# Expert-gather pipeline: ring slots rebalanced between the U and V rows, V gathers and weighted sums delayed by a few slots, and the query and coefficient steps moved within each turn

A Trainium2 kernel in raw Bass, reviewed for correctness before it was run.

## The reference

~~~python
import math
import jax, jax.numpy as jnp
from jax import lax
import numpy as np
D_MODEL = 1024
BATCH = 1
SEQ = 256
DEPTH = 2
BLOCK = 128
MLA_HEADS = 8
MLA_NOPE = 64
MLA_ROPE = 32
MLA_V = 64
MLA_Q_RANK = 256
MLA_KV_RANK = 128
ROPE_BASE = 10000.0
CONV_CH = 256
CONV_GROUPS = 4
CONV_WIDTH = 31
SWA_HEADS = 4
SWA_KV_HEADS = 2
SWA_HEAD_DIM = 64
WINDOW = 128
MLA_OUT = MLA_HEADS * MLA_V
SWA_OUT = SWA_HEADS * SWA_HEAD_DIM
D_MIX = MLA_OUT + CONV_CH + SWA_OUT
IN_SPLITS = (MLA_Q_RANK, MLA_KV_RANK, MLA_ROPE, 2 * CONV_CH,
             SWA_HEADS * SWA_HEAD_DIM, SWA_KV_HEADS * SWA_HEAD_DIM, SWA_KV_HEADS * SWA_HEAD_DIM)
D_IN = 256 + 128 + 32 + 512 + 256 + 128 + 128
N_SUBKEYS = 128
N_EXPERTS = N_SUBKEYS * N_SUBKEYS
PEER_HEADS = 8
PEER_QDIM = 256
PEER_TOPK = 16
DN_ALPHA = (2 * DEPTH) ** 0.25
DN_BETA = (8 * DEPTH) ** -0.25
EPS = 1e-6
ADA_SCALE = 0.1
kernel_name = "hybrid_mla_conformer_swa_peer_deepnorm"
def layer_norm(x, g, b):
    xf = x.astype(jnp.float32)
    mu = jnp.mean(xf, axis=-1, keepdims=True)
    var = jnp.mean(jnp.square(xf - mu), axis=-1, keepdims=True)
    return ((xf - mu) * lax.rsqrt(var + EPS)).astype(x.dtype) * g + b
def rms_norm(x, g):
    xf = x.astype(jnp.float32)
    return (xf * lax.rsqrt(jnp.mean(xf * xf, axis=-1, keepdims=True) + EPS)).astype(x.dtype) * g
def rope_tables(seq, dim, dtype):
    inv = 1.0 / (ROPE_BASE ** (jnp.arange(0, dim, 2, dtype=jnp.float32) / dim))
    ang = jnp.arange(seq, dtype=jnp.float32)[:, None] * inv[None, :]
    return jnp.cos(ang).astype(dtype), jnp.sin(ang).astype(dtype)
def apply_rope(t, cos, sin):
    half = t.shape[-1] // 2
    t1, t2 = t[..., :half], t[..., half:]
    return jnp.concatenate([t1 * cos - t2 * sin, t1 * sin + t2 * cos], axis=-1)
def mla_attention(c_q, c_kv, k_rope, g_q, w_uq, g_kv, w_ukv, cos, sin):
    B, S, _ = c_q.shape
    q = (rms_norm(c_q, g_q) @ w_uq).reshape(B, S, MLA_HEADS, MLA_NOPE + MLA_ROPE)
    q_nope = q[..., :MLA_NOPE]
    q_rope = apply_rope(q[..., MLA_NOPE:], cos[:, None, :], sin[:, None, :])
    k_rope = apply_rope(k_rope, cos, sin)
    kv = (rms_norm(c_kv, g_kv) @ w_ukv).reshape(B, S, MLA_HEADS, MLA_NOPE + MLA_V)
    k_nope, v = kv[..., :MLA_NOPE], kv[..., MLA_NOPE:]
    scale = (MLA_NOPE + MLA_ROPE) ** -0.5
    nb = S // BLOCK
    qn_b = q_nope.reshape(B, nb, BLOCK, MLA_HEADS, MLA_NOPE).transpose(1, 0, 2, 3, 4)
    qr_b = q_rope.reshape(B, nb, BLOCK, MLA_HEADS, MLA_ROPE).transpose(1, 0, 2, 3, 4)
    kpos = jnp.arange(S)
    def one_block(args):
        qn, qr, n = args
        s = (jnp.einsum('bqhd,bkhd->bhqk', qn, k_nope)
             + jnp.einsum('bqhr,bkr->bhqk', qr, k_rope)).astype(jnp.float32) * scale
        qpos = n * BLOCK + jnp.arange(BLOCK)
        s = jnp.where(kpos[None, :] <= qpos[:, None], s, -jnp.inf)
        p = jax.nn.softmax(s, axis=-1).astype(v.dtype)
        return jnp.einsum('bhqk,bkhd->bqhd', p, v)
    out = lax.map(one_block, (qn_b, qr_b, jnp.arange(nb)))
    return out.transpose(1, 0, 2, 3, 4).reshape(B, S, MLA_OUT)
def conformer_conv(u, w_dw, b_dw, g_ln, b_ln, w_pw, b_pw):
    a, gate = jnp.split(u, 2, axis=-1)
    h = a * jax.nn.sigmoid(gate)
    h = lax.conv_general_dilated(h, w_dw[:, None, :], window_strides=(1,),
                                 padding=[(CONV_WIDTH - 1, 0)],
                                 dimension_numbers=('NWC', 'WIO', 'NWC'),
                                 feature_group_count=CONV_CH) + b_dw
    h = jax.nn.silu(layer_norm(h, g_ln, b_ln))
    return h @ w_pw + b_pw
def swa_attention(q, k, v, sinks):
    B, S, _ = q.shape
    nb = S // BLOCK
    G = SWA_HEADS // SWA_KV_HEADS
    q = q.reshape(B, nb, BLOCK, SWA_KV_HEADS, G, SWA_HEAD_DIM)
    k = k.reshape(B, nb, BLOCK, SWA_KV_HEADS, SWA_HEAD_DIM)
    v = v.reshape(B, nb, BLOCK, SWA_KV_HEADS, SWA_HEAD_DIM)
    def with_prev(t):
        prev = jnp.pad(t, ((0, 0), (1, 0), (0, 0), (0, 0), (0, 0)))[:, :-1]
        return jnp.concatenate([prev, t], axis=2)
    kb, vb = with_prev(k), with_prev(v)
    s = jnp.einsum('bnqhgd,bnkhd->bnhgqk', q, kb).astype(jnp.float32) * (SWA_HEAD_DIM ** -0.5)
    i = jnp.arange(BLOCK)[:, None]
    j = jnp.arange(2 * BLOCK)[None, :]
    rel = i + BLOCK - j
    band = (rel >= 0) & (rel < WINDOW)
    valid = (jnp.arange(nb)[:, None, None] > 0) | (j >= BLOCK)[None]
    mask = band[None] & valid
    s = jnp.where(mask[None, :, None, None], s, -jnp.inf)
    sink = sinks.astype(jnp.float32).reshape(SWA_KV_HEADS, G)[None, None, :, :, None, None]
    m = jnp.maximum(jnp.max(s, axis=-1, keepdims=True), sink)
    p = jnp.exp(s - m)
    p = (p / (jnp.sum(p, axis=-1, keepdims=True) + jnp.exp(sink - m))).astype(vb.dtype)
    o = jnp.einsum('bnhgqk,bnkhd->bnqhgd', p, vb)
    return o.reshape(B, S, SWA_OUT)
def peer(h, w_pq, sub_keys, u_tab, v_tab):
    B, S, D = h.shape
    q = (h @ w_pq).reshape(B, S, PEER_HEADS, 2, PEER_QDIM // 2)
    sc = jnp.einsum('bshpd,hpnd->bshpn', q, sub_keys).astype(jnp.float32)
    s1, i1 = lax.top_k(sc[..., 0, :], PEER_TOPK)
    s2, i2 = lax.top_k(sc[..., 1, :], PEER_TOPK)
    cand = (s1[..., :, None] + s2[..., None, :]).reshape(B, S, PEER_HEADS, PEER_TOPK * PEER_TOPK)
    cidx = (i1[..., :, None] * N_SUBKEYS + i2[..., None, :]).reshape(B, S, PEER_HEADS, PEER_TOPK * PEER_TOPK)
    top_s, pos = lax.top_k(cand, PEER_TOPK)
    eidx = jnp.take_along_axis(cidx, pos, axis=-1)
    gate = jax.nn.softmax(top_s, axis=-1).astype(h.dtype)
    nb = S // BLOCK
    HK = PEER_HEADS * PEER_TOPK
    hb = h.reshape(B, nb, BLOCK, D).transpose(1, 0, 2, 3)
    eb = eidx.reshape(B, nb, BLOCK, HK).transpose(1, 0, 2, 3)
    gb = gate.reshape(B, nb, BLOCK, HK).transpose(1, 0, 2, 3)
    def one_block(args):
        xb, e, g = args
        a = jax.nn.gelu(jnp.einsum('bqd,bqkd->bqk', xb, u_tab[e]), approximate=False)
        return jnp.einsum('bqk,bqkd->bqd', g * a, v_tab[e])
    out = lax.map(one_block, (hb, eb, gb))
    return out.transpose(1, 0, 2, 3).reshape(B, S, D)
def setup_inputs(seed: int = 0) -> dict:
    key = jax.random.key(seed)
    ks = jax.random.split(key, 32)
    f32 = jnp.float32
    L, D = DEPTH, D_MODEL
    def nrm(k, shape, scale):
        return jax.random.normal(k, shape, f32) * scale
    def gain(k, shape):
        return 1.0 + 0.02 * jax.random.normal(k, shape, f32)
    return {
        "x": nrm(ks[0], (BATCH, SEQ, D), 1.0),
        "c": nrm(ks[1], (BATCH, D), 1.0),
        "w_ada": nrm(ks[2], (L, D, 6 * D), ADA_SCALE * D ** -0.5),
        "b_ada": nrm(ks[3], (L, 6 * D), 0.02),
        "w_in": nrm(ks[4], (L, D, D_IN), D ** -0.5),
        "g_q": gain(ks[5], (L, MLA_Q_RANK)),
        "w_uq": nrm(ks[6], (L, MLA_Q_RANK, MLA_HEADS * (MLA_NOPE + MLA_ROPE)), MLA_Q_RANK ** -0.5),
        "g_kv": gain(ks[7], (L, MLA_KV_RANK)),
        "w_ukv": nrm(ks[8], (L, MLA_KV_RANK, MLA_HEADS * (MLA_NOPE + MLA_V)), MLA_KV_RANK ** -0.5),
        "w_dw": nrm(ks[9], (L, CONV_WIDTH, CONV_CH), CONV_WIDTH ** -0.5),
        "b_dw": nrm(ks[10], (L, CONV_CH), 0.02),
        "g_conv": gain(ks[11], (L, CONV_CH)),
        "b_conv": nrm(ks[12], (L, CONV_CH), 0.02),
        "w_pw": nrm(ks[13], (L, CONV_CH, CONV_CH), CONV_CH ** -0.5),
        "b_pw": nrm(ks[14], (L, CONV_CH), 0.02),
        "sinks": nrm(ks[15], (L, SWA_HEADS), 1.0),
        "w_o": nrm(ks[16], (L, D_MIX, D), DN_BETA * D_MIX ** -0.5),
        "g_ln1": gain(ks[17], (L, D)),
        "b_ln1": nrm(ks[18], (L, D), 0.02),
        "w_pq": nrm(ks[19], (L, D, PEER_HEADS * PEER_QDIM), D ** -0.5),
        "sub_keys": nrm(ks[20], (L, PEER_HEADS, 2, N_SUBKEYS, PEER_QDIM // 2), (PEER_QDIM // 2) ** -0.5),
        "u_tab": nrm(ks[21], (L, N_EXPERTS, D), D ** -0.5),
        "v_tab": nrm(ks[22], (L, N_EXPERTS, D), DN_BETA),
        "g_ln2": gain(ks[23], (L, D)),
        "b_ln2": nrm(ks[24], (L, D), 0.02),
    }
def reference(x, c, w_ada, b_ada, w_in, g_q, w_uq, g_kv, w_ukv, w_dw, b_dw, g_conv, b_conv,
              w_pw, b_pw, sinks, w_o, g_ln1, b_ln1, w_pq, sub_keys, u_tab, v_tab, g_ln2, b_ln2):
    B, S, _ = x.shape
    cos, sin = rope_tables(S, MLA_ROPE, x.dtype)
    cs = jax.nn.silu(c)
    offsets = [int(o) for o in np.cumsum(IN_SPLITS)[:-1]]
    for l in range(DEPTH):
        mod = cs @ w_ada[l] + b_ada[l]
        sh1, sc1, gt1, sh2, sc2, gt2 = [m[:, None, :] for m in jnp.split(mod, 6, axis=-1)]
        h = x * (1.0 + sc1) + sh1
        proj = h @ w_in[l]
        c_q, c_kv, k_r, conv_u, q_s, k_s, v_s = jnp.split(proj, offsets, axis=-1)
        o_mla = mla_attention(c_q, c_kv, k_r, g_q[l], w_uq[l], g_kv[l], w_ukv[l], cos, sin)
        o_conv = conformer_conv(conv_u, w_dw[l], b_dw[l], g_conv[l], b_conv[l], w_pw[l], b_pw[l])
        o_swa = swa_attention(q_s, k_s, v_s, sinks[l])
        mix = jnp.concatenate([o_mla, o_conv, o_swa], axis=-1) @ w_o[l]
        x = layer_norm(DN_ALPHA * x + (1.0 + gt1) * mix, g_ln1[l], b_ln1[l])
        h = x * (1.0 + sc2) + sh2
        y = peer(h, w_pq[l], sub_keys[l], u_tab[l], v_tab[l])
        x = layer_norm(DN_ALPHA * x + (1.0 + gt2) * y, g_ln2[l], b_ln2[l])
    return x
_drawn_inputs = setup_inputs
def setup_inputs(seed=0):
    import zlib
    import numpy as np
    out = dict(_drawn_inputs(seed))
    spreads = {}
    factors = {'g_q': 4.278, 'g_kv': 3.329, 'g_conv': 2.699, 'b_conv': 3.123, 'sinks': 5.752}
    for name, (base, spread) in spreads.items():
        noise = np.random.default_rng([zlib.crc32(name.encode()), seed]).standard_normal(out[name].shape)
        drawn = base * np.exp(spread * noise) if base else spread * noise
        out[name] = __import__('jax').numpy.asarray(drawn.astype(out[name].dtype))
    for name, factor in factors.items():
        out[name] = (out[name] * factor).astype(out[name].dtype)
    return out
~~~

## The kernel before

This version passed the check below.

Parts that the change does not touch are left out, as marked.

~~~python
import concourse.bass as bass
from concourse import mybir
from concourse.alu_op_type import AluOpType as ALU
from contextlib import ExitStack
F32 = mybir.dt.float32
U32 = mybir.dt.uint32
ACT = mybir.ActivationFunctionType
AX = mybir.AxisListType
P = 128
LAYERS = 2
D = 1024
SEQ = 256
TB = SEQ // P
KC = D // P
Q_RANK, KV_RANK, ROPE, CONV, TAPS = 256, 128, 32, 256, 31
MH, NOPE, MV = 8, 64, 64
QK = NOPE + ROPE
SH, SKV, SD = 4, 2, 64
AH = MH + SH
O_CQ, O_CKV, O_KR, O_CONV = 0, 256, 384, 416
O_QS, O_KS, O_VS = 928, 1184, 1312
D_IN = 1440
PROJ_N = D_IN // 3
CC = CONV // P
PAD = TAPS - 1
PH, PK, TOPK, NSUB = 8, 128, 16, 128
NEXP = NSUB * NSUB
ALPHA = float((2 * LAYERS) ** 0.25)
EPS = 1e-6
MLA_SCALE = float(QK) ** -0.5
SWA_SCALE = float(SD) ** -0.5
LOWEST = -3.0e38
MASKED = -1.0e30
SH1, SC1, GT1, SH2, SC2, GT2 = range(6)
G_LN1, B_LN1, G_LN2, B_LN2 = range(4)
RECTS = [(0, 1, 16), (1, 1, 8), (2, 2, 5), (4, 4, 3), (8, 8, 1)]
NCAND = sum(na * nb for _, na, nb in RECTS)
TOKS = P // TOPK
RUNS = P // TOKS
QUAD = 32
PER_QUAD = QUAD // TOKS
C_ID = 0
C_FULL = C_ID + P
C_BAND = C_FULL + 2 * P
C_COS = C_BAND + 2 * P
C_SIN = C_COS + TB * ROPE // 2
C_IOTA = C_SIN + TB * ROPE // 2
C_ONES = C_IOTA + NCAND
C_LOW = C_ONES + P
C_HIGH = C_LOW + TOKS
C_COLUMN = C_HIGH + RUNS
C_PICKROW = C_COLUMN + PER_QUAD * QUAD
C_END = C_PICKROW + 1
Z_IDX, Z_COEF = 448, 448 + RUNS
BLOCKS = LAYERS * TB
TURNS = BLOCKS * PH
UR = 4
VR = 8
PICK_PARTS = 8
SMALL_LOADS = 11
ADA_N = 512
ADA_CHUNKS = 6 * D // ADA_N
ADA_C = ADA_N // P
COLS_B = 6 * KC
WIN_SLOTS = 5
WO_SLOTS = 4
WO_ORDER = (0, 1, 2, 3, 6, 7, 4, 5)
DIAGS = 12
DIAG_STEP = 6
CONV_STEPS = CC * TAPS
BASE = (-140, 0, PH * TOPK, 2 * PH * TOPK)
LAST_SLOT = TURNS * TOPK
def head_of(g):
    o = g % PH
    return o if g // PH % TB == 0 else PH - 1 - o
def wpq_loads():
    held, user, loads = {}, {}, []
    for g in range(TURNS):
        what = (g // (PH * TB), head_of(g))
        b = what[1] % 2
        if held.get(b) != what:
            loads.append((g, what[0], what[1], user.get(b)))
            held[b] = what
        user[b] = g
    return loads
def wpq_count(g):
    b = head_of(g) % 2
    return sum(1 for load in wpq_loads() if load[2] % 2 == b and load[0] <= g)
def ada_slot(l, c):
    if l:
        return 85 + 4.2 * c if c < 10 else (214, 225)[c - 10]
    return BASE[0] + (0, 1, 2, 3, 28.5, 33.5, 42.25, 49.5, 51.5, 56)[c] if c < 10 else (-12, 2)[c - 10]
SK_SLOT = {0: 75, 2: 79}
BACK_X = {0: 118, 1: 82, 2: 82, 3: 82}
def gate_slot(m):
    return (m + 1) * PH * TOPK - (1 if m < BLOCKS - 1 else 20)
def bank_uses():
    uses = []
    def use(fill, take, *names):
        uses.extend((fill, take, name) for name in names)
    for l in range(LAYERS):
        for c in range(ADA_CHUNKS):
            at = ada_slot(l, c)
            use(at, at + 0.75, ("ad", l, c))
            use(at + 1.25, at + 2, ("as", l, c))
    for m in range(BLOCKS):
        l, t = divmod(m, TB)
        sk = SK_SLOT.get(m)
        for fill, take, names in (
                (5, 6, "xa"), (6, 7, "xb"), (8, 23, "p0 p1 p2"), (24, 24.5, "ra rb" if l else ""), (25, 26, "sq sk"),
                (27, 28, "cn"), (28, 29, "glu" if t else "glu wd"), (30, 30.5, "q0 q1"), (31, 32, "kv0 kv1"),
                (31, 44, "cv"), (36, 36.5, "hq0 hq1"), (37, 38, "hk0 hk1"), (39, 40, "s0 s1"),
                (41, 42, "s2 s3" if t else "s2"), (43, 44, "s4 s5" if t else ""), (45, 45.5, "cr"), (46, 47, "pw"),
                (48, 49, "pt0 pt1 pt2"), (50, 51, "pt3 pt4 pt5" if t else ""), (53, 54, "o0 o1"), (55, 56, "ot0 ot1"),
                (57, 58, "g0 g1"), (59, 74, "w0 w1"), (77, 78, "na nb"),
                (sk, (sk or 0) + 0.5, "" if t else "sk0 sk1 sk2"), ((sk or 0) + 1, (sk or 0) + 1.5, "" if t else "sk3"),
                (BACK_X[m], BACK_X[m] + 1, "rc rd")):
            use(BASE[m] + (fill or 0), BASE[m] + take, *((name, m) for name in names.split()))
        use(gate_slot(m), gate_slot(m) + 1, ("l0", m), ("l1", m))
    until, count, places = [-1000.0] * 3, [0] * 3, {}
    for fill, take, name in sorted(uses, key=lambda u: u[0]):
        bank = min(range(3), key=lambda b: until[b])
        assert until[bank] <= fill, name
        places[name] = (bank, count[bank])
        until[bank], count[bank] = take, count[bank] + 1
    return places
def in_slot_order(*jobs):
    ahead = [[next(job), n, job] for n, job in enumerate(jobs)]
    def upto(slot):
        while ahead:
            first = min(ahead, key=lambda a: (a[0], a[1]))
# ... lines 132 to 135 left out
            except StopIteration:
                ahead.remove(first)
    return upto
class Chain:
    def __init__(self, eng, sem):
# ... lines 141 to 147 left out
def build(nc, x, c, w_ada, b_ada, w_in, g_q, w_uq, g_kv, w_ukv, w_dw, b_dw, g_conv, b_conv, w_pw,
          b_pw, sinks, w_o, g_ln1, b_ln1, w_pq, sub_keys, u_tab, v_tab, g_ln2, b_ln2, consts, out):
    ctx = ExitStack()
    with ctx:
        def sb(name, shape, dt=F32):
            return ctx.enter_context(nc.sbuf_tensor(name, shape, dt))
        cst = sb("cst", [P, C_END])
        ring = sb("ring", [P, UR + VR, D])
        xs = sb("xs", [P, TB, D])
        h = sb("h", [P, D])
        hT = sb("hT", [P, KC, SEQ])
        wpq = sb("wpq", [P, 2, KC * 2 * PK])
        skT = sb("skT", [P, 2 * PH, NSUB])
        wo = sb("wo", [P, WO_SLOTS * D])
        win = sb("win", [P, WIN_SLOTS * D_IN])
# ... lines 163 to 258 left out
        hnT = view(win, 6784, CC, P)
        sk_raw = view(win, 0, 2 * PH, PK)
        last_rows = view(win, 0, 2, D)
        S = view(rows3, 0, AH, 2 * P)
# ... lines 263 to 266 left out
        eq = view(junk, 0, TOPK // 2, NCAND)
        ring_all = ring[:, :, :].rearrange("p s n -> p (s n)")
        half_n = KC // 2 * ADA_N
        ada_places = [view(ring_all, b * half_n, KC // 2, ADA_N) for b in range(6)] + \
# ... lines 271 to 278 left out
        def bank(name, n=512):
            return ctx.enter_context(nc.psum_tensor(name, [P, n], F32))
        Y = [bank("y0"), bank("y1")]
        HP = bank("hp", D)
        Q_BANK = bank("qb")
        SHARED = [bank(f"m{i}") for i in range(3)]
# ... lines 285 to 296 left out
        XN_ORDER = [(1, 0), (1, 1), (2, 0), (1, 2), (2, 1), (1, 3), (2, 2), (2, 3)]
# ... lines 298 to 306 left out
        s = {n: ctx.enter_context(nc.semaphore(n)) for n in names}
        u_in = [ctx.enter_context(nc.semaphore(f"u_in{i}")) for i in range(UR)]
        v_in = [ctx.enter_context(nc.semaphore(f"v_in{i}")) for i in range(VR)]
# ... lines 310 to 322 left out
        def _(sp):
# ... lines 324 to 338 left out
            def output_weights(m, slot, after):
# ... lines 340 to 343 left out
                for j in range(WO_SLOTS, KC):
                    yield BASE[m] + 60 + 2 * (j - WO_SLOTS)
                    sp.wait_ge(s["wo_used"], WO_SLOTS * m + j - WO_SLOTS + 1)
                    wo_load(m, j)
# ... lines 348 to 360 left out
            def startup():
                yield BASE[0]
                sp.dma_start(cst[:, :], consts).then_inc(s["consts_in"], 16)
                sp.dma_start(ccol[:, :], c.rearrange("b (k p) -> p (b k)", p=P), allow_slow_non_contiguous=True).then_inc(s["c_in"], 16)
# ... lines 365 to 381 left out
                for k in range(5, 7):
                    full(sp, ("ad", 0, k - 4))
                    ada_load(0, k)
                yield BASE[0] + 25
                for hd in range(2):
                    wpq_load(0, hd)
                for k in range(7, 10):
                    yield ada_slot(0, k - 3) + 0.5
                    full(sp, ("ad", 0, k - 3))
                    ada_load(0, k)
                yield BASE[0] + 77
                full(sp, ("w1", 0))
                ada_load(0, 10)
# ... lines 395 to 397 left out
            def first_keys():
                yield BASE[0] + 54.5
                full(sp, ("o1", 0))
                sp.dma_start(sk_raw, sub_keys[0].rearrange("h q n d -> n (h q) d")).then_inc(s["skr_in"], 16)
            def input_weights(m, slot, after):
                yield slot
                full(sp, after)
                for k in range(WIN_SLOTS):
                    win_load(m, k)
                for k in range(WIN_SLOTS, KC):
                    yield BASE[m] + 9 + 2 * (k - WIN_SLOTS)
                    sp.wait_ge(s["win_used"], 3 * m + k - WIN_SLOTS + 1)
                    win_load(m, k)
            def second_layer():
                yield 77
                full(sp, ("w1", 1))
                ada_load(1, 0)
                taken(sp, ("w1", 1))
                small_load(1)
                for k in range(1, 10):
                    yield ada_slot(1, k - 1) + 1
                    full(sp, ("ad", 1, k - 1))
                    ada_load(1, k)
                yield BASE[2] + 54.5
                full(sp, ("o1", 2))
                sp.dma_start(sk_raw, sub_keys[1].rearrange("h q n d -> n (h q) d")).then_inc(s["skr_in"], 16)
                for k in range(10, ADA_CHUNKS):
                    yield BASE[2] + 77 if k == 10 else ada_slot(1, k - 1) + 1
                    full(sp, ("w1", 2) if k == 10 else ("ad", 1, k - 1))
                    ada_load(1, k)
                yield BASE[3] + 90
                full(sp, ("pw", 3))
                for j, w in enumerate((g_ln2, b_ln2)):
                    sp.dma_start(last_rows[:, j, :], w[1:2, :].to_broadcast([P, D])).then_inc(s["ln_in"], 16)
            def query_weights():
                for g, l, hd, last in wpq_loads():
                    if last is not None:
                        yield TOPK * (last - 3) + 13
                        sp.wait_ge(s["q_made"], last + 1)
                        wpq_load(l, hd)
            def stores():
                for t in range(TB):
                    yield LAST_SLOT if t else (BLOCKS - 1) * P + 10
                    sp.wait_ge(s["out_ready"], t + 1)
                    sp.dma_start(out[0, t * P:(t + 1) * P, :], xs[:, t, :]).then_inc(s["out_stored"], 16)
            upto = in_slot_order(startup(), output_weights(0, BASE[0] + 20, ("ad", 0, 3)), first_keys(),
                                 input_weights(1, -62, ("sk3", 0)), query_weights(),
                                 output_weights(1, 30, ("ad", 0, 11)), second_layer(),
                                 input_weights(2, BASE[2] - 20, ("pw", 1)),
                                 output_weights(2, BASE[2] + 33, ("ad", 1, 9)),
                                 input_weights(3, BASE[3] - 20, ("sk3", 2)),
                                 output_weights(3, BASE[3] + 30, ("ad", 1, ADA_CHUNKS - 1)), stores())
            upto(LAST_SLOT)
            sp.wait_ge(s["out_stored"], 16 * TB)
        @block.gpsimd
        def _(pool):
            def gather_u(g, k):
                n = g * TOPK + k
                if k == 0:
                    pool.wait_ge(s["idx_ready"], g + 1)
                if n >= UR:
                    pool.wait_ge(s["u_used"], n - UR + 1)
                nc.gpsimd.indirect_dma_start(
                    out=ring[:, n % UR, :], out_offset=None, in_=u_flat,
                    in_offset=bass.IndirectOffsetOnAxis(ap=uidx[:, g % 2, k:k + 1], axis=0)
                ).then_inc(u_in[n % UR], 16)
            def gather_v(g, k):
                n = g * TOPK + k
                if k == 0:
                    pool.wait_ge(s["vidx_ready"], g + 1)
                if n >= VR:
                    pool.wait_ge(s["v_used"], n - VR + 1)
                nc.gpsimd.indirect_dma_start(
                    out=ring[:, UR + n % VR, :], out_offset=None, in_=v_flat,
                    in_offset=bass.IndirectOffsetOnAxis(ap=vidx[:, g % 3, run_of(k):run_of(k) + 1], axis=0)
                ).then_inc(v_in[n % VR], 16)
            full(pool, ("ad", 0, 9))
            for i in range(-1, TURNS):
                for k in range(TOPK):
                    if i + 1 < TURNS:
                        gather_u(i + 1, k)
                    if i >= 0:
                        gather_v(i, k)
        @block.scalar
        def _(act):
            copy = nc.scalar.copy
            f = nc.scalar.activation
            chain = Chain(act, s["act_chain"])
            def normalise(to, src, st):
                chain(f(st[:, 2:3], st[:, 0:1], ACT.Sqrt))
                chain.sync()
                chain(f(st[:, 3:4], st[:, 1:2], ACT.Copy, scale=st[:, 2:3]))
                chain.sync()
                return f(to, src, ACT.Identity, scale=st[:, 2:3], bias=st[:, 3:4])
            def modulation(l):
                for k in range(ADA_CHUNKS):
                    yield ada_slot(l, k) + 0.75
                    if k:
                        full(act, ("as", l, k - 1))
                    bank = full(act, ("ad", l, k))
                    copy(rowbuf[:, :], bank[:, :]).then_inc(out_of(("ad", l, k)), 1)
            def second_norm(m, b):
                t = m % TB
                last = m == BLOCKS - 1
                if not last:
                    yield b
                    act.wait_ge(s["y_made"], m + 1)
                    copy(h[:, 0:512], Y[0][:, :])
                    copy(h[:, 512:D], Y[1][:, :]).then_inc(s["y_out"], 1)
                yield gate_slot(m) + 1
                for n in range(2):
                    bank = full(act, (f"l{n}", m))
                    copy(grow[:, n * 512:(n + 1) * 512], bank[:, :]).then_inc(out_of((f"l{n}", m)), 1)
                yield b + 4
                act.wait_ge(s["ln_stats"], xn_count(2, m))
                normalise(xs[:, t, :], xs[:, t, :], stat[:, 14:18]).then_inc(s["xn_out"], 1)
            def mixing(m, b):
                l, t = divmod(m, TB)
                cut = slice(t * P, (t + 1) * P)
                for half, name in enumerate(("xa", "xb")):
# ... lines 518 to 677 left out
                    bank = full(act, (name, m))
                    copy(xs[:, t, n * 512:(n + 1) * 512], bank[:, :]).then_inc(out_of((name, m)), 1)
            def keys_out(m, b):
                for n in range(4):
                    if n % 3 == 0:
                        yield b + SK_SLOT[m] + (1.5 if n else 0.5)
                    bank = full(act, (f"sk{n}", m))
                    copy(skT[:, 4 * n:4 * n + 4, :], rows(bank, P, 4)).then_inc(out_of((f"sk{n}", m)), 1)
            def query_out(g):
                act.wait_ge(s["q_made"], g + 1)
                copy(qrow[:, :], Q_BANK[:, 0:2 * PK]).then_inc(s["q_out"], 1)
            def turned_query_out(g):
                act.wait_ge(s["qT_made"], g + 1)
                copy(qT2[:, :, :], rows(Q_BANK[:, 2 * P:4 * P], P, 2)).then_inc(s["qT_out"], 1)
            def scores_out(g):
                act.wait_ge(s["s_made"], g + 1)
                if g >= 2:
                    act.wait_ge(s["idx_ready"], g - 1)
                copy(sc[:, g % 2, :, :], rows(Q_BANK[:, 0:2 * P], P, 2)).then_inc(s["s_out"], 1)
            def gate_exp(g):
                j = g % 2
                act.wait_ge(s["picks_ready"], g + 1)
                f(gexp[:, j, :], best[:, j, :], ACT.Exp, bias=nbest[:, j:j + 1],
                  accum_out=gsum[:, j:j + 1]).then_inc(s["gate_out"], 1)
            def gelu(g):
                act.wait_ge(s["u_used"], (g + 1) * TOPK)
                f(gel[:, g % 2, :], dots[:, g % 2, :], ACT.Gelu).then_inc(s["gelu_out"], 1)
            act.wait_ge(s["c_in"], 16)
            f(ccol[:, :], ccol[:, :], ACT.Silu).then_inc(s["cs_ready"], 1)
            act.wait_ge(s["cols_made"], 1)
            nb, nl = LAYERS * COLS_B, 4 * LAYERS * KC
            copy(colT[:, 0:nb], Y[0][:, 0:nb])
            copy(colT[:, nb:nb + nl], Y[1][:, 0:nl]).then_inc(s["cols_out"], 1)
            upto = in_slot_order(modulation(0), mixing(0, BASE[0]), mixing(1, BASE[1]), modulation(1),
                                 second_norm(0, BASE[2]), mixing(2, BASE[2]), second_norm(1, BASE[3]), mixing(3, BASE[3]),
                                 second_norm(2, (BLOCKS - 1) * P), second_norm(3, LAST_SLOT))
            for i in range(-3, TURNS):
                for k in range(TOPK):
                    upto(i * TOPK + k)
                    if k == 6 and 0 <= i + 2 < TURNS:
                        gate_exp(i + 2)
                    if i + 3 < TURNS:
                        if k == 8:
                            query_out(i + 3)
                        if k == 10:
                            turned_query_out(i + 3)
                        if k == 12:
                            scores_out(i + 3)
                    if k == 15 and 0 <= i + 1 < TURNS:
                        gelu(i + 1)
            upto(LAST_SLOT + P)
        @block.vector
        def _(dve):
            v = nc.vector
            chain = Chain(dve, s["dve_chain"])
            def statistics(src, n, st, at, done):
                parts = max(1, n // 512)
                for q in range(parts):
                    cut = slice(q * (n // parts), (q + 1) * (n // parts))
                    chain(v.bn_stats(st[:, 6 * q:6 * q + 6], src[:, cut]))
                chain.sync()
                chain(v.bn_aggr(st[:, at - 2:at], st[:, 0:6 * parts]))
                chain.sync()
                chain(v.tensor_scalar(st[:, at - 1:at], st[:, at - 1:at], EPS, None, ALU.add))
                chain(v.tensor_scalar(st[:, at + 1:at + 2], st[:, at - 2:at - 1], -1.0, None, ALU.mult))
                chain.sync()
                v.reciprocal(st[:, at:at + 1], st[:, at - 1:at]).then_inc(done, 1)
            def modulation(l):
                def fold(scale, shift, gain, offset):
                    scale = modc[:, l, scale * KC:(scale + 1) * KC]
                    shift = modc[:, l, shift * KC:(shift + 1) * KC]
                    chain.sync()
                    chain(v.scalar_tensor_tensor(lift[:, :], scale, 1.0, offset, ALU.add, ALU.mult))
                    chain.sync()
                    chain(v.tensor_tensor(shift, shift, lift[:, :], ALU.add))
                    chain(v.scalar_tensor_tensor(scale, scale, 1.0, gain, ALU.add, ALU.mult))
                for k in range(ADA_CHUNKS):
                    yield ada_slot(l, k) + 2.0
                    bank = full(dve, ("as", l, k))
                    lo, hi = k * ADA_C, (k + 1) * ADA_C
                    chain(v.tensor_tensor(modc[:, l, lo:hi], bank[:, 0:ADA_C],
                                          colT[:, l * COLS_B + lo:l * COLS_B + hi], ALU.add))
# ... lines 760 to 769 left out
                    if k in (3, 5, 9, 11):
                        chain.sync()
                        dve.sem_inc(s["cols_ready"], 1)
            def second_norm(m, b):
                l, t = divmod(m, TB)
                xt, ht = xs[:, t, :], h[:, :]
                yield b + 1
                taken(dve, ("l1", m))
                if m < BLOCKS - 1:
                    dve.wait_ge(s["y_out"], m + 1)
                    chain(v.scalar_tensor_tensor(ht, grow, 1.0, ht, ALU.add, ALU.mult))
# ... lines 781 to 800 left out
            def mixing(m, b):
                l, t = divmod(m, TB)
                xt, ht = xs[:, t, :], h[:, :]
                half = ROPE // 2
# ... lines 805 to 903 left out
            def picks(g, part):
# ... lines 905 to 926 left out
                elif part == 3:
                    chain(v.tensor_scalar(topf[:, 0, :], topf[:, 0, :], float(NSUB), float(NEXP * (g // (PH * TB))),
                                          ALU.mult, ALU.add))
                    chain(v.max_index(pos[:, 0:8], best[:, j, 0:8], cand[:, :]))
# ... lines 931 to 961 left out
            def product(g, k):
                n = g * TOPK + k
                if g % PH == 0 and k == 0:
                    dve.wait_ge(s["h_made"], g // PH + 1)
                dve.wait_ge(u_in[n % UR], 16 * (n // UR + 1))
                v.scalar_tensor_tensor(ring[:, n % UR, :], ring[:, n % UR, :], 1.0, HP[:, :], ALU.mult,
                                       ALU.mult, accum_out=dots[:, g % 2, k:k + 1]).then_inc(s["u_used"], 1)
            def coefficients(g):
                j = g % 2
                dve.wait_ge(s["gate_out"], g + 1)
                chain(v.reciprocal(ginv[:, j:j + 1], gsum[:, j:j + 1]))
                dve.wait_ge(s["gelu_out"], g + 1)
                chain.sync()
                chain(v.scalar_tensor_tensor(coef[:, :], gel[:, j, :], ginv[:, j:j + 1], gexp[:, j, :],
                                             ALU.mult, ALU.mult))
                chain.sync()
                v.tensor_tensor(spread_coef[:, :, :], over(coef[:, :], TOKS), each(low_mask, TOPK), ALU.mult
                                ).then_inc(s["coef_ready"], 1)
            def turn_indices(g):
                if g >= 3:
                    dve.wait_ge(s["v_used"], (g - 2) * TOPK)
                dve.wait_ge(s["idx_turned"], g + 1)
                v.tensor_copy(vidx[:, g % 3, :], Q_BANK[:, Z_IDX:Z_IDX + RUNS]).then_inc(s["vidx_ready"], 1)
            def placements(g):
                dve.wait_ge(s["coef_turned"], g + 1)
                for q in range(P // QUAD):
                    lo = q * PER_QUAD
                    e = v.tensor_tensor(place[:, g % 2, lo:lo + PER_QUAD, :], column_mask,
                                        each(Q_BANK[:, Z_COEF + lo:Z_COEF + lo + PER_QUAD], QUAD), ALU.mult)
                e.then_inc(s["place_ready"], 1)
            dve.wait_ge(s["consts_in"], 16)
            dve.wait_ge(s["cs_ready"], 1)
            chain(v.memset(cpad[:, :, :], 0.0))
            chain.sync()
            for n in range(2):
                v.tensor_copy(cpad[:, n, 0:QUAD], ccol[:, n * (KC - 1):n * (KC - 1) + 1].to_broadcast([P, QUAD])
                              ).then_inc(s["cpad_ready"], 1)
            dve.wait_ge(s["cols_out"], 1)
            upto = in_slot_order(modulation(0), mixing(0, BASE[0]), mixing(1, BASE[1]), modulation(1),
                                 second_norm(0, BASE[2]), mixing(2, BASE[2]), second_norm(1, BASE[3]), mixing(3, BASE[3]),
                                 second_norm(2, (BLOCKS - 1) * P), second_norm(3, LAST_SLOT))
            for i in range(-2, TURNS):
                for k in range(TOPK):
                    if 0 <= i + 1 < TURNS:
                        product(i + 1, k)
                    if k == 1 and i >= 0:
                        coefficients(i)
                    if k == 2 and i >= 0:
                        placements(i)
                    if k == 2 and 0 <= i + 1 < TURNS:
                        turn_indices(i + 1)
                    upto(i * TOPK + k)
                    if k < PICK_PARTS and i + 2 < TURNS:
                        picks(i + 2, k)
            upto(LAST_SLOT + P)
        @block.tensor
        def _(pe):
            mm = nc.tensor.matmul
            tr = nc.tensor.transpose
            made = [0] * 3
            def fill(name):
                b, n = place_of[name]
                assert made[b] == n, name
                made[b] += 1
                if n:
                    pe.wait_ge(s[f"bank_out{b}"], n)
                return SHARED[b]
            def filled(e, name):
                e.then_inc(s[f"bank_full{place_of[name][0]}"], 1)
            def spread(l, part, names):
                for n, name in enumerate(names):
                    bank = fill(name)
                    for k in range(4):
                        e = mm(bank[:, k * P:(k + 1) * P], mcol(l, part, 4 * n + k).to_broadcast([P, P]), ident,
                               start=True, stop=True)
                    filled(e, name)
            def turned(names, src):
                for n, name in enumerate(names):
                    bank = fill(name)
                    for k in range(4):
                        e = tr(bank[:, k * P:(k + 1) * P], src(4 * n + k), ident)
                    filled(e, name)
            def modulation(l):
# ... lines 1045 to 1072 left out
            def mixing(m, b):
                l, t = divmod(m, TB)
                cut = slice(t * P, (t + 1) * P)
                for half, name in enumerate(("xa", "xb")):
# ... lines 1077 to 1276 left out
            def keys(m, b):
                for n in range(4):
                    if n % 3 == 0:
                        yield b + SK_SLOT[m] + n // 3
                    if n == 0:
                        pe.wait_ge(s["skr_in"], 16 * (m // TB + 1))
                        if m:
                            pe.wait_ge(s["s_made"], PH * m)
                    bank = fill((f"sk{n}", m))
                    for k in range(4):
                        e = tr(bank[:, k * P:(k + 1) * P], sk_raw[:, 4 * n + k, :], ident)
                    filled(e, (f"sk{n}", m))
            def block_rows(m):
                if m:
                    pe.wait_ge(s["u_used"], PH * TOPK * m)
                pe.wait_ge(s["h2T_out"], m + 1)
                for k in range(KC):
                    e = tr(HP[:, k * P:(k + 1) * P], hT[:, k, m % TB * P:(m % TB + 1) * P], ident)
                e.then_inc(s["h_made"], 1)
            def first_rows():
                yield -30
                block_rows(0)
            def query_products(g, ks):
                if ks[0] == 0:
                    pe.wait_ge(s[f"wpq_in{head_of(g) % 2}"], 16 * wpq_count(g))
                    pe.wait_ge(s["h2T_out"], g // PH + 1)
                    if g:
                        pe.wait_ge(s["s_out"], g)
                    if g >= 2:
                        pe.wait_ge(s["vidx_ready"], g - 1)
                    if g >= 3:
                        pe.wait_ge(s["place_ready"], g - 2)
                t = g // PH % TB
                for k in ks:
                    e = mm(Q_BANK[:, 0:2 * PK], hT[:, k, t * P:(t + 1) * P], wpq_w[head_of(g) % 2][:, k, :],
                           start=k == 0, stop=k == KC - 1)
                if ks[-1] == KC - 1:
                    e.then_inc(s["q_made"], 1)
            def query_transposes(g):
                pe.wait_ge(s["q_out"], g + 1)
                for q in range(2):
                    e = tr(Q_BANK[:, (2 + q) * P:(3 + q) * P], qrow[:, q * PK:(q + 1) * PK], ident)
                e.then_inc(s["qT_made"], 1)
            def query_scores(g):
                pe.wait_ge(s["qT_out"], g + 1)
                if g % (PH * TB) == 0:
                    for n in range(4):
                        taken(pe, (f"sk{n}", g // PH))
                for q in range(2):
                    e = mm(Q_BANK[:, q * P:(q + 1) * P], qT2[:, q, :], skT[:, head_of(g) * 2 + q, :], start=True, stop=True)
                e.then_inc(s["s_made"], 1)
            def turn_index(g):
                pe.wait_ge(s["idx_spread"], g + 1)
                pe.wait_ge(s["s_out"], min(g + 2, TURNS))
                if g:
                    pe.wait_ge(s["vidx_ready"], g)
                if g >= 2:
                    pe.wait_ge(s["place_ready"], g - 1)
                mm(Q_BANK[:, Z_IDX:Z_IDX + RUNS], spread_idx[:, :, :].rearrange("p a k -> p (a k)"), high_mask,
                   start=True, stop=True).then_inc(s["idx_turned"], 1)
            def turn_coef(g):
                pe.wait_ge(s["coef_ready"], g + 1)
                pe.wait_ge(s["vidx_ready"], g + 1)
                pe.wait_ge(s["s_out"], min(g + 3, TURNS))
                mm(Q_BANK[:, Z_COEF:Z_COEF + RUNS], spread_coef[:, :, :].rearrange("p a k -> p (a k)"), high_mask,
                   start=True, stop=True).then_inc(s["coef_turned"], 1)
            def weigh(g, ks):
                for k in ks:
                    pe.wait_ge(v_in[k % VR], 16 * ((g * TOPK + k) // VR + 1))
                if ks[0] == 0:
                    pe.wait_ge(s["place_ready"], g + 1)
                for n in range(2):
                    for k in ks:
                        lo = QUAD * (run_of(k) // PER_QUAD)
                        e = mm(Y[n][lo:lo + QUAD, :], place[:, g % 2, run_of(k), :],
                               ring[:, UR + k % VR, n * 512:(n + 1) * 512],
                               start=False, stop=False, tile_position=(0, lo))
                        if n == 1:
                            e.then_inc(s["v_used"], 1)
            def clear_sums(m):
                if m:
                    pe.wait_ge(s["y_out"], m)
                else:
                    pe.wait_ge(s["cols_out"], 1)
                for n in range(2):
                    mm(Y[n][:, :], zero_row, any_row, start=True, stop=False)
            def close_sums():
                for n in range(2):
                    e = mm(Y[n][:, :], zero_row, any_row, start=False, stop=True)
                e.then_inc(s["y_made"], 1)
            pe.wait_ge(s["consts_in"], 16)
            pe.wait_ge(s["rows_in"], 16 * 5)
            tr(Y[0][:, 0:LAYERS * COLS_B], raw_b, ident[0:LAYERS * COLS_B, 0:LAYERS * COLS_B])
            n = 4 * LAYERS * KC
            tr(Y[1][:, 0:n], raw_ln, ident[0:n, 0:n]).then_inc(s["cols_made"], 1)
            pe.wait_ge(s["cs_ready"], 1)
            pe.wait_ge(s["cpad_ready"], 2)
            upto = in_slot_order(modulation(0), modulation_columns(0), mixing(0, BASE[0]), first_rows(),
                                 mixing(1, BASE[1]), modulation(1), modulation_columns(1), gate(0), mixing(2, BASE[2]), gate(1), mixing(3, BASE[3]), gate(2), gate(3))
            for i in range(-3, TURNS):
                if i >= 0 and (i + 1) % PH == 0 and i + 1 < TURNS:
                    block_rows((i + 1) // PH)
                if i >= 0:
                    if i % PH == 0:
                        clear_sums(i // PH)
                    turn_coef(i)
                for k in range(TOPK):
                    if i >= 0 and k % 2:
                        weigh(i, (k - 1, k))
                    if i + 3 < TURNS:
                        if 4 <= k < 8:
                            query_products(i + 3, range(2 * k - 8, 2 * k - 6))
                        if k == 9:
                            query_transposes(i + 3)
                        if k == 11:
                            query_scores(i + 3)
                    upto(i * TOPK + k)
                    if k == 14 and 0 <= i + 2 < TURNS:
                        turn_index(i + 2)
                if i >= 0 and i % PH == PH - 1:
                    close_sums()
def shape_constants(np):
    k = np.zeros((P, C_END), np.float32)
    i, j = np.arange(P)[:, None], np.arange(P)[None, :]
    k[:, C_ID:C_ID + P] = i == j
    own = np.where(j <= i, 0.0, MASKED)
    k[:, C_FULL + P:C_FULL + 2 * P] = own
    k[:, C_BAND:C_BAND + P] = np.where(j > i, 0.0, MASKED)
    k[:, C_BAND + P:C_BAND + 2 * P] = own
    half = ROPE // 2
    inv = (1.0 / (np.float32(10000.0) ** (np.arange(0, ROPE, 2, dtype=np.float32) / np.float32(ROPE)))).astype(np.float32)
    for t in range(TB):
        ang = (np.arange(t * P, (t + 1) * P, dtype=np.float32)[:, None] * inv[None, :]).astype(np.float32)
        k[:, C_COS + t * half:C_COS + (t + 1) * half] = np.cos(ang)
        k[:, C_SIN + t * half:C_SIN + (t + 1) * half] = np.sin(ang)
    k[:, C_IOTA:C_IOTA + NCAND] = np.arange(NCAND)
    k[:, C_ONES:C_ONES + P] = 1.0
    k[:, C_LOW:C_LOW + TOKS] = i % TOKS == np.arange(TOKS)[None, :]
    k[:, C_HIGH:C_HIGH + RUNS] = i // TOKS == np.arange(RUNS)[None, :]
    m = np.arange(QUAD)[None, :]
    for q in range(PER_QUAD):
        k[:, C_COLUMN + q * QUAD:C_COLUMN + (q + 1) * QUAD] = TOKS * q + i // TOPK == m
    k[:, C_PICKROW:C_PICKROW + 1] = i % QUAD == 0
    return k
_INS = ["x", "c", "w_ada", "b_ada", "w_in", "g_q", "w_uq", "g_kv", "w_ukv", "w_dw", "b_dw", "g_conv", "b_conv",
        "w_pw", "b_pw", "sinks", "w_o", "g_ln1", "b_ln1", "w_pq", "sub_keys", "u_tab", "v_tab", "g_ln2", "b_ln2"]
def kernel(**inputs):
    import numpy as _np
    import concourse.bacc as _bacc
    from concourse import mybir as _mybir
    from concourse.bass_utils import run_bass_kernel_spmd as _run
    nc = _bacc.Bacc("TRN2", target_bir_lowering=False, num_devices=1)
    arrays, args = {}, []
    for name in _INS:
        a = _np.ascontiguousarray(inputs[name])
        arrays[f"in_{name}"] = a
        args.append(nc.dram_tensor(f"in_{name}", a.shape, _mybir.dt.from_np(a.dtype), kind="ExternalInput").ap())
    k = shape_constants(_np)
    arrays["in_consts"] = k
    args.append(nc.dram_tensor("in_consts", k.shape, _mybir.dt.float32, kind="ExternalInput").ap())
    args.append(nc.dram_tensor("out_0", (1, SEQ, D), _mybir.dt.float32, kind="ExternalOutput").ap())
# ... lines 1438 to 1441 left out
~~~

## The change

The change evens out the two gather rings, from 4 U and 8 V slots to 6 and 6, and runs the V side of the expert lookup `LAG = 4` slots later. Each turn's coefficients and placement matrices then have time to be made before their V rows are needed. V gathers, `weigh`, `clear_sums` and `close_sums` move back by `LAG`, and so do the later blocks' `BASE`, the first three gate slots, two modulation slots and the final stores. `turn_coef` moves to step 2 of a turn, `placements` to step 3, and the query products, transposes and scores move one step later.

~~~diff
--- before.py
+++ after.py
@@ -53,10 +53,11 @@
 C_END = C_PICKROW + 1
 Z_IDX, Z_COEF = 448, 448 + RUNS
 BLOCKS = LAYERS * TB
 TURNS = BLOCKS * PH
-UR = 4
-VR = 8
+UR = 6
+VR = 6
+LAG = 4
 PICK_PARTS = 8
 SMALL_LOADS = 11
 ADA_N = 512
 ADA_CHUNKS = 6 * D // ADA_N
@@ -67,9 +68,9 @@
 WO_ORDER = (0, 1, 2, 3, 6, 7, 4, 5)
 DIAGS = 12
 DIAG_STEP = 6
 CONV_STEPS = CC * TAPS
-BASE = (-140, 0, PH * TOPK, 2 * PH * TOPK)
+BASE = (-140, 0, PH * TOPK + LAG, 2 * PH * TOPK + LAG)
 LAST_SLOT = TURNS * TOPK
 def head_of(g):
     o = g % PH
     return o if g // PH % TB == 0 else PH - 1 - o
@@ -87,14 +88,14 @@
     b = head_of(g) % 2
     return sum(1 for load in wpq_loads() if load[2] % 2 == b and load[0] <= g)
 def ada_slot(l, c):
     if l:
-        return 85 + 4.2 * c if c < 10 else (214, 225)[c - 10]
+        return 85 + 4.2 * c if c < 10 else (218, 229)[c - 10]
     return BASE[0] + (0, 1, 2, 3, 28.5, 33.5, 42.25, 49.5, 51.5, 56)[c] if c < 10 else (-12, 2)[c - 10]
 SK_SLOT = {0: 75, 2: 79}
 BACK_X = {0: 118, 1: 82, 2: 82, 3: 82}
 def gate_slot(m):
-    return (m + 1) * PH * TOPK - (1 if m < BLOCKS - 1 else 20)
+    return (m + 1) * PH * TOPK + (LAG - 1 if m < BLOCKS - 1 else -20)
 def bank_uses():
     uses = []
     def use(fill, take, *names):
         uses.extend((fill, take, name) for name in names)
@@ -436,9 +437,9 @@
                         sp.wait_ge(s["q_made"], last + 1)
                         wpq_load(l, hd)
             def stores():
                 for t in range(TB):
-                    yield LAST_SLOT if t else (BLOCKS - 1) * P + 10
+                    yield LAST_SLOT + LAG if t else (BLOCKS - 1) * P + LAG + 10
                     sp.wait_ge(s["out_ready"], t + 1)
                     sp.dma_start(out[0, t * P:(t + 1) * P, :], xs[:, t, :]).then_inc(s["out_stored"], 16)
             upto = in_slot_order(startup(), output_weights(0, BASE[0] + 20, ("ad", 0, 3)), first_keys(),
                                  input_weights(1, -62, ("sk3", 0)), query_weights(),
@@ -446,9 +447,9 @@
                                  input_weights(2, BASE[2] - 20, ("pw", 1)),
                                  output_weights(2, BASE[2] + 33, ("ad", 1, 9)),
                                  input_weights(3, BASE[3] - 20, ("sk3", 2)),
                                  output_weights(3, BASE[3] + 30, ("ad", 1, ADA_CHUNKS - 1)), stores())
-            upto(LAST_SLOT)
+            upto(LAST_SLOT + LAG)
             sp.wait_ge(s["out_stored"], 16 * TB)
         @block.gpsimd
         def _(pool):
             def gather_u(g, k):
@@ -471,14 +472,13 @@
                     out=ring[:, UR + n % VR, :], out_offset=None, in_=v_flat,
                     in_offset=bass.IndirectOffsetOnAxis(ap=vidx[:, g % 3, run_of(k):run_of(k) + 1], axis=0)
                 ).then_inc(v_in[n % VR], 16)
             full(pool, ("ad", 0, 9))
-            for i in range(-1, TURNS):
-                for k in range(TOPK):
-                    if i + 1 < TURNS:
-                        gather_u(i + 1, k)
-                    if i >= 0:
-                        gather_v(i, k)
+            for n in range(-TOPK, TURNS * TOPK + LAG):
+                if n + TOPK < TURNS * TOPK:
+                    gather_u(*divmod(n + TOPK, TOPK))
+                if n >= LAG:
+                    gather_v(*divmod(n - LAG, TOPK))
         @block.scalar
         def _(act):
             copy = nc.scalar.copy
             f = nc.scalar.activation
@@ -709,20 +709,20 @@
             copy(colT[:, 0:nb], Y[0][:, 0:nb])
             copy(colT[:, nb:nb + nl], Y[1][:, 0:nl]).then_inc(s["cols_out"], 1)
             upto = in_slot_order(modulation(0), mixing(0, BASE[0]), mixing(1, BASE[1]), modulation(1),
                                  second_norm(0, BASE[2]), mixing(2, BASE[2]), second_norm(1, BASE[3]), mixing(3, BASE[3]),
-                                 second_norm(2, (BLOCKS - 1) * P), second_norm(3, LAST_SLOT))
+                                 second_norm(2, (BLOCKS - 1) * P + LAG), second_norm(3, LAST_SLOT + LAG))
             for i in range(-3, TURNS):
                 for k in range(TOPK):
                     upto(i * TOPK + k)
                     if k == 6 and 0 <= i + 2 < TURNS:
                         gate_exp(i + 2)
                     if i + 3 < TURNS:
-                        if k == 8:
+                        if k == 9:
                             query_out(i + 3)
-                        if k == 10:
+                        if k == 11:
                             turned_query_out(i + 3)
-                        if k == 12:
+                        if k == 13:
                             scores_out(i + 3)
                     if k == 15 and 0 <= i + 1 < TURNS:
                         gelu(i + 1)
             upto(LAST_SLOT + P)
@@ -998,16 +998,16 @@
                               ).then_inc(s["cpad_ready"], 1)
             dve.wait_ge(s["cols_out"], 1)
             upto = in_slot_order(modulation(0), mixing(0, BASE[0]), mixing(1, BASE[1]), modulation(1),
                                  second_norm(0, BASE[2]), mixing(2, BASE[2]), second_norm(1, BASE[3]), mixing(3, BASE[3]),
-                                 second_norm(2, (BLOCKS - 1) * P), second_norm(3, LAST_SLOT))
+                                 second_norm(2, (BLOCKS - 1) * P + LAG), second_norm(3, LAST_SLOT + LAG))
             for i in range(-2, TURNS):
                 for k in range(TOPK):
                     if 0 <= i + 1 < TURNS:
                         product(i + 1, k)
                     if k == 1 and i >= 0:
                         coefficients(i)
-                    if k == 2 and i >= 0:
+                    if k == 3 and i >= 0:
                         placements(i)
                     if k == 2 and 0 <= i + 1 < TURNS:
                         turn_indices(i + 1)
                     upto(i * TOPK + k)
@@ -1341,16 +1341,17 @@
                 mm(Q_BANK[:, Z_COEF:Z_COEF + RUNS], spread_coef[:, :, :].rearrange("p a k -> p (a k)"), high_mask,
                    start=True, stop=True).then_inc(s["coef_turned"], 1)
             def weigh(g, ks):
                 for k in ks:
-                    pe.wait_ge(v_in[k % VR], 16 * ((g * TOPK + k) // VR + 1))
+                    n = g * TOPK + k
+                    pe.wait_ge(v_in[n % VR], 16 * (n // VR + 1))
                 if ks[0] == 0:
                     pe.wait_ge(s["place_ready"], g + 1)
                 for n in range(2):
                     for k in ks:
                         lo = QUAD * (run_of(k) // PER_QUAD)
                         e = mm(Y[n][lo:lo + QUAD, :], place[:, g % 2, run_of(k), :],
-                               ring[:, UR + k % VR, n * 512:(n + 1) * 512],
+                               ring[:, UR + (g * TOPK + k) % VR, n * 512:(n + 1) * 512],
                                start=False, stop=False, tile_position=(0, lo))
                         if n == 1:
                             e.then_inc(s["v_used"], 1)
             def clear_sums(m):
@@ -1372,30 +1373,31 @@
             pe.wait_ge(s["cs_ready"], 1)
             pe.wait_ge(s["cpad_ready"], 2)
             upto = in_slot_order(modulation(0), modulation_columns(0), mixing(0, BASE[0]), first_rows(),
                                  mixing(1, BASE[1]), modulation(1), modulation_columns(1), gate(0), mixing(2, BASE[2]), gate(1), mixing(3, BASE[3]), gate(2), gate(3))
-            for i in range(-3, TURNS):
+            for i in range(-3, TURNS + 1):
                 if i >= 0 and (i + 1) % PH == 0 and i + 1 < TURNS:
                     block_rows((i + 1) // PH)
-                if i >= 0:
-                    if i % PH == 0:
-                        clear_sums(i // PH)
-                    turn_coef(i)
-                for k in range(TOPK):
-                    if i >= 0 and k % 2:
-                        weigh(i, (k - 1, k))
+                for k in range(TOPK if i < TURNS else LAG):
+                    g, p = divmod(i * TOPK + k - LAG, TOPK)
+                    if g >= 0 and g % PH == 0 and p == 0:
+                        clear_sums(g // PH)
+                    if k == 2 and 0 <= i < TURNS:
+                        turn_coef(i)
+                    if g >= 0 and p % 2:
+                        weigh(g, (p - 1, p))
                     if i + 3 < TURNS:
-                        if 4 <= k < 8:
-                            query_products(i + 3, range(2 * k - 8, 2 * k - 6))
-                        if k == 9:
+                        if 5 <= k < 9:
+                            query_products(i + 3, range(2 * k - 10, 2 * k - 8))
+                        if k == 10:
                             query_transposes(i + 3)
-                        if k == 11:
+                        if k == 12:
                             query_scores(i + 3)
                     upto(i * TOPK + k)
                     if k == 14 and 0 <= i + 2 < TURNS:
                         turn_index(i + 2)
-                if i >= 0 and i % PH == PH - 1:
-                    close_sums()
+                    if g >= 0 and g % PH == PH - 1 and p == TOPK - 1:
+                        close_sums()
 def shape_constants(np):
     k = np.zeros((P, C_END), np.float32)
     i, j = np.arange(P)[:, None], np.arange(P)[None, :]
     k[:, C_ID:C_ID + P] = i == j
~~~

## The check

The check is the build for the chip, then a run in the instruction-level simulator with its race detector on. The run must end, and the outputs must be finite and agree with the reference within bounds. The ways it can end:

A. it passes
B. a data race: two accesses to the same memory (SBUF, PSUM or DRAM) that nothing orders, a PSUM bank conflict among them
C. a semaphore race: a wait that different increments can meet, or an increment or clear that is not ordered with a wait and can change what the wait sees
D. deadlock or hang: instructions wait on each other for ever, whether the build finds the cycle, the simulator stops, or the run times out
E. NaN or inf turns up in an output or on the way
F. wrong values: finite, but they differ from the reference by more than the check allows
G. a read of memory that was never written or still holds another tile's data, or an access out of bounds
H. the build refuses the kernel: no space, an operand or instruction that the hardware rules do not allow, or a check of the builder such as low-precision accumulation
I. the chip stops the program with an error

## The review, before the run

**Rings.**
- Both sizes sum to 12, so the `ada_places` visible over `ring_all` (6 × 2048 = 12 × 1024 elements) still cover exactly the ring. `full(pool, ("ad", 0, 9))` still guards the first gather.
- 16 is not a multiple of 6, so indexing must use the global count. `weigh` now does: `v_in[n % VR], 16 * (n // VR + 1)`, with the same modulus on the ring read.
- `gather_v` waits `v_used >= n - VR + 1`, so each `v_in` semaphore has one DMA in flight. The U ring is guarded the same way. Safe.

**Trip counts.**
- Pool runs n = -16..515, so U covers 0..511 and V covers 0..511.
- PE's extra trip i = 32 has k = 0..3 and gives g = 31, p = 12..15. The last `close_sums` falls at slot 515, so `y_made` reaches 4.
- For block 0, `close_sums` is at slot 131. ACT copies Y at `BASE[2]` = 132, and `clear_sums(1)` at slot 132 waits `y_out >= 1`. No cycle.

**Progress.**
- `gather_v` at step n needs V rows up to n-10 used, so at most PE slot n-5.
- `placements(i)` at DVE step 3 needs `turn_coef(i)` at PE step 2. `query_products` at step 5 needs `placements(i)`. ACT follows at 9, 11 and 13, and PE at 10, 12 and 14. No deadlock found.

**Buffers.**
- `place[:, g % 2]`: `weigh(i-2)` ends at PE slot 16(i-1)+3, before `turn_coef(i)`, whose completion `placements(i)` awaits. Safe.
- `vidx[:, g % 3]`: guarded by `v_used >= (g - 2) * TOPK`. Safe.
- `spread_coef`: the previous reader is closed by `placements(i-1)`. Safe.

**Shared banks.** Gates move to 131, 259 and 387, and the late modulation slots to 218 and 229. They keep their distance to the shifted `BASE`. `ad 1 9` ends by 124.8, so the `bank_uses` assertion should hold.

**Q_BANK, the least trusted place.** It is 512 fp32, exactly one 2 KiB PSUM bank. PE writes queries, transposes, scores, indices (columns 448–463) and coefficients (464–479) there; ACT and DVE read it. The Trainium skill's PSUM page says a TensorE write and a VectorE read of the same bank and quadrant collide even at disjoint columns. The existing waits follow that rule: `turn_index` waits on `s_out` although the score columns are disjoint from its own.

Pending reads at each PE write, in trip i:
- `query_products(i+3)` waits `vidx_ready >= i+2`, `place_ready >= i+1` and `s_out >= i+3`. All closed.
- `turn_index(i+2)` waits `s_out >= i+4`, `vidx_ready >= i+2` and `place_ready >= i+1`. All closed.
- `turn_coef(i)` waits `coef_ready >= i+1`, `vidx_ready >= i+1` and `s_out >= i+3`. `vidx_ready = i+1` only says that `turn_indices(i)` has read. `turn_index(i+1)` was written at step 14 of trip i-1, and its reader `turn_indices(i+1)` may still be pending.

Before the change, DVE ran `placements(i)` and then `turn_indices(i+1)`, both at k == 2. The wait `coef_turned >= g + 1` in `placements` therefore put the index read after the coefficient write.

Now `turn_indices(i+1)` runs at k == 2 and `placements(i)` at k == 3, so that order is gone. Once `coefficients(i)` at k == 1 raises `coef_ready`, PE may write 464–479 on all 128 partitions while DVE copies 448–463. `turn_indices(i+1)` waits only `idx_turned >= i+2` and an old `v_used`, so neither direction is ordered.

The first pair is `turn_coef(0)` against `turn_indices(1)`, and it recurs every turn up to i = 30. `turn_coef` would need `vidx_ready >= min(g + 2, TURNS)`. The columns differ, so values would probably survive in the simulator. The fault is a bank conflict that a race detector should report.

**Numerics.** Each row still receives the same products in the same accumulation order. No new NaN source is visible.

Chances: A 15, B 72, C 2, D 5, E 1, F 2, G 1, H 2, I 0.

Forecast: B

## The result

The version failed with a data race.

~~~text
PsumBankConflict: PSUM bank conflict (core 0): DVE READ(qb) and the earlier PE WRITE(qb) both use PSUM bank 4, partitions 0-31, and nothing orders them: the earlier instruction is PE instruction #416 and engine DVE is only synchronized with PE instructions through #415. Two engines may not access one 2048-byte PSUM bank within the same 32-partition quadrant at the same time, reads included and whether or not their bytes overlap (here partitions 0-127 on PE and 0-127 on DVE): the bank is one single-ported RAM per partition and the hardware does not arbitrate. On trn2 the NEFF runs to completion and NRT reports TRAINIUM_NC_ERROR_TYPE_PSUM_COLLISION (NRT_EXEC_COMPLETED_WITH_ERR, code 1004), a colliding read can return corrupted data and a colliding Activation or DVE write is mostly dropped; measured for every pairing of a PE write, an Activation read or write and a DVE read or write in one block, clean across quadrants and across banks. Order the two with a semaphore wait, or put them on different banks. (neuron-cc's scheduler fences such pairs, in a pass concourse does not run; Tile serializes the accesses to each PSUM bank.)
Prior Instruction I-10536 :  PE Matmult wait:S[s_out]>=3 out=[dt.float32@qb_set+464:[[512, 128], [1, 16]]] in=[dt.float32@cst_set+894:[[1039, 128], [1, 16]], dt.float32@spread_coef_set:[[128, 128], [1, 128]]] start_tensor_calc=True stop_tensor_calc=True tile_size=(128, 128) tile_position=(0, 0)  update:S[coef_turned]++1
Current Instruction I-6326 : DVE TensorCopy wait:S[idx_turned]>=2 out=[dt.uint32@vidx_set+16:[[48, 128], [1, 16]]] in=[dt.float32@qb_set+448:[[512, 128], [1, 16]]]  update:S[vidx_ready]++1
~~~

## The repair

A later version passed the same check. Against the failing version:

~~~diff
--- before.py
+++ after.py
@@ -998,24 +998,24 @@
                               ).then_inc(s["cpad_ready"], 1)
             dve.wait_ge(s["cols_out"], 1)
             upto = in_slot_order(modulation(0), mixing(0, BASE[0]), mixing(1, BASE[1]), modulation(1),
                                  second_norm(0, BASE[2]), mixing(2, BASE[2]), second_norm(1, BASE[3]), mixing(3, BASE[3]),
                                  second_norm(2, (BLOCKS - 1) * P + LAG), second_norm(3, LAST_SLOT + LAG))
             for i in range(-2, TURNS):
                 for k in range(TOPK):
                     if 0 <= i + 1 < TURNS:
                         product(i + 1, k)
+                    if k == 1 and 0 <= i + 1 < TURNS:
+                        turn_indices(i + 1)
                     if k == 1 and i >= 0:
                         coefficients(i)
                     if k == 3 and i >= 0:
                         placements(i)
-                    if k == 2 and 0 <= i + 1 < TURNS:
-                        turn_indices(i + 1)
                     upto(i * TOPK + k)
                     if k < PICK_PARTS and i + 2 < TURNS:
                         picks(i + 2, k)
             upto(LAST_SLOT + P)
         @block.tensor
         def _(pe):
             mm = nc.tensor.matmul
             tr = nc.tensor.transpose
             made = [0] * 3
@@ -1330,19 +1330,19 @@
                 pe.wait_ge(s["s_out"], min(g + 2, TURNS))
                 if g:
                     pe.wait_ge(s["vidx_ready"], g)
                 if g >= 2:
                     pe.wait_ge(s["place_ready"], g - 1)
                 mm(Q_BANK[:, Z_IDX:Z_IDX + RUNS], spread_idx[:, :, :].rearrange("p a k -> p (a k)"), high_mask,
                    start=True, stop=True).then_inc(s["idx_turned"], 1)
             def turn_coef(g):
                 pe.wait_ge(s["coef_ready"], g + 1)
-                pe.wait_ge(s["vidx_ready"], g + 1)
+                pe.wait_ge(s["vidx_ready"], min(g + 2, TURNS))
                 pe.wait_ge(s["s_out"], min(g + 3, TURNS))
                 mm(Q_BANK[:, Z_COEF:Z_COEF + RUNS], spread_coef[:, :, :].rearrange("p a k -> p (a k)"), high_mask,
                    start=True, stop=True).then_inc(s["coef_turned"], 1)
             def weigh(g, ks):
                 for k in ks:
                     n = g * TOPK + k
                     pe.wait_ge(v_in[n % VR], 16 * (n // VR + 1))
                 if ks[0] == 0:
                     pe.wait_ge(s["place_ready"], g + 1)
~~~

## Which parts matter

Each of these was run through the same check:

- only the part of the repair at lines 1007 to 1007 (from `if k == 1 and i >= 0:`) of the failing version: failed with a data race, as before
- only the part of the repair at lines 1011 to 1012 (from `if k == 2 and 0 <= i + 1 < TURNS:`) of the failing version: deadlocked ("DeadlockException: Deadlock detected! / simulate(): machine quiescent with 24 timeline(s) still parked — deadlock: /   core 0 I-10416: parked on DeviceAcquire { device: Engine { engine: PE, component: WAIT_STAGE }, role: OTHER, parts: DeviceParts { mask: 65535, mode: 0 } }")
- only the part of the repair at lines 1339 to 1339 (from `pe.wait_ge(s["vidx_ready"], g + 1)`) of the failing version: passed the check

## Why

**The fault.** `Q_BANK` is 512 fp32 columns, one 2 KiB PSUM bank. In each turn PE writes the coefficient columns with `mm(Q_BANK[:, Z_COEF:Z_COEF + RUNS], ...)` in `turn_coef(i)`. In the same trip, DVE reads the index columns with `v.tensor_copy(vidx[:, g % 3, :], Q_BANK[:, Z_IDX:Z_IDX + RUNS])` in `turn_indices(i + 1)`. The columns differ (464 up against 448 up), but the bank and all four quadrants are shared.

Before the change, DVE ran both `placements(i)` and `turn_indices(i + 1)` at `k == 2`, with `placements` first in the code. `placements` begins with `dve.wait_ge(s["coef_turned"], g + 1)`. The index read that followed it therefore came after the coefficient write. That is why `pe.wait_ge(s["vidx_ready"], g + 1)` in `turn_coef` was enough.

The change moved `placements` to `if k == 3 and i >= 0:` and left `turn_indices` at `k == 2`. Now `coefficients(i)` at `k == 1` raises `coef_ready`, one of the counts that `turn_coef(i)` waits for. At `k == 2` on DVE comes `turn_indices(i + 1)`, which waits on `idx_turned >= i + 2` and, from g = 3, on an old `v_used` count. The wait for `coef_turned >= i + 1` no longer stands in front of it. On PE, `vidx_ready >= i + 1` covers the index reads only up to `turn_indices(i)`. Neither direction is ordered.

**The message.** The PE instruction waits on `s_out>=3` and writes `qb_set+464`. Since `min(g + 3, TURNS)` is 3 only for g = 0, it is `turn_coef(0)`. The DVE instruction waits on `idx_turned>=2` and writes `vidx_set+16`, so it is `turn_indices(1)`. This is trip i = 0, the first in which both steps exist. The same pair recurs in every trip up to i = 30.

**The repair.** One line decides: `pe.wait_ge(s["vidx_ready"], min(g + 2, TURNS))`. That part alone passed. It makes `turn_coef(i)` wait for the completion of `turn_indices(i + 1)`, whose copy carries the `vidx_ready` increment. This is a real cure, because the write now follows the read through a semaphore.

It closes no cycle. `turn_index(i + 1)` stands on PE at step 14 of trip i-1, before `turn_coef(i)`. On DVE, `turn_indices(i + 1)` stands before `placements(i)`, the step that waits for `turn_coef(i)`. The `min` matters for g = 31, since `vidx_ready` ends at 32.

**The other lines.** The move of `turn_indices` to `k == 1` is not needed.
- Its added lines alone leave the old call in place. `turn_indices` then runs twice per turn, and the second copy still follows `coefficients`. That run failed with a data race as before.
- Its removed lines alone leave no call at all, so nothing raises `vidx_ready`. On PE, the first wait on it in code order is in `query_products(2)`, trip i = -1, which needs `vidx_ready >= 1`. The step that should raise it, `turn_indices(0)` on DVE in the same trip, no longer exists. That run deadlocked. The printed text does not tie `I-10416` to a line.

**Not settled.** Both halves of the move without the new wait were not run. In code order the index read would then precede the `coef_ready` increment, but whether the check accepts that is not shown. What the move gains in time is not shown either.

## On a chip

Yes, in any turn where the write and the read overlap in time. The Trainium skill's PSUM page says a TensorE write and a VectorE read of one bank and quadrant raise `PSUM_COLLISION` even at disjoint columns, the run ends with status 1004, and the read mostly returns wrong data; here that data is `vidx`, the row numbers of the V gathers. No chip run of this kernel is shown.

## The review in hindsight

The review forecast B and named the exact pair, `turn_coef(0)` against `turn_indices(1)`, which the tool's `s_out>=3` and `vidx_set+16` confirm.

The deciding step was to list, for PE writes into `Q_BANK`, which reads of the bank could still be pending. It treated the bank, not the columns, as the shared thing. It found that `vidx_ready = i+1` "only says that `turn_indices(i)` has read". It then asked what had ordered the next read before the change, and found the `coef_turned` wait in `placements`, which had stood in front of `turn_indices` at the same `k`.

Its proposed wait, `vidx_ready >= min(g + 2, TURNS)`, is the one line that passed alone. That passing run also bears out its clearance of the rings, the trip counts and the progress argument for this check. Its list is headed "each PE write" but leaves out `query_transposes` and `query_scores`, which did no harm here.

## What to carry to other kernels

When a step is moved within an engine's schedule, list what its waits ordered for the steps behind it, not only for itself. Here a later read had been protected only by a wait inside an unrelated earlier step.

Check PSUM by bank and quadrant: for each PE write, name every read or write of the bank by another engine that could overlap it, before or after, and the semaphore count that orders the two. Disjoint columns prove nothing.
